# A change to a kernel

A Trainium2 kernel in Tile for eight cores. Each change is traced through the code before it is run; then its result is given, and at the end why.

## The reference

~~~python
import math
import jax, jax.numpy as jnp
from jax import lax
import numpy as np
D_MODEL = 2048
BATCH = 1
SEQ = 256
DEPTH = 1
N_META = 16
N_HEADS = 8
N_KV_HEADS = 2
HEAD_DIM = 128
ATTN_WIDTH = N_HEADS * HEAD_DIM
KV_WIDTH = N_KV_HEADS * HEAD_DIM
N_IDX_HEADS = 16
IDX_DIM = 64
TOPK_MAX = 256
CONV_WIDTH = D_MODEL // 2
CONV_K = 3
D_FF = 5632
ROPE_THETA = 500000.0
ROT_DIV = 4
Q_BLOCK = 128
EPS = 1e-6
kernel_name = "hybrid_dsa_shortconv_macaron_block"
SPLITS = [ATTN_WIDTH, KV_WIDTH, KV_WIDTH, N_IDX_HEADS * IDX_DIM, IDX_DIM, N_IDX_HEADS,
          CONV_WIDTH, CONV_WIDTH, CONV_WIDTH, D_MODEL, D_MODEL]
IN_COLS = int(sum(SPLITS))
SPLIT_POINTS = [int(v) for v in np.cumsum(SPLITS)[:-1]]
def rms_norm(x, g):
    xf = x.astype(jnp.float32)
    y = xf * lax.rsqrt(jnp.mean(xf * xf, axis=-1, keepdims=True) + EPS)
    return (y * g.astype(jnp.float32)).astype(x.dtype)
def swiglu(x, w_gate, w_up, w_down):
    return (jax.nn.silu(x @ w_gate) * (x @ w_up)) @ w_down
def rope_tables(n_pos, rot_dim):
    inv = ROPE_THETA ** (-jnp.arange(0, rot_dim, 2, dtype=jnp.float32) / rot_dim)
    ang = jnp.arange(n_pos, dtype=jnp.float32)[:, None] * inv[None, :]
    return jnp.cos(ang), jnp.sin(ang)
def partial_rope(x, cos, sin):
    half = cos.shape[-1]
    rot = 2 * half
    x1 = x[..., :half].astype(jnp.float32)
    x2 = x[..., half:rot].astype(jnp.float32)
    c = cos[None, :, None, :]
    s = sin[None, :, None, :]
    r1 = (x1 * c - x2 * s).astype(x.dtype)
    r2 = (x2 * c + x1 * s).astype(x.dtype)
    return jnp.concatenate([r1, r2, x[..., rot:]], axis=-1)
def causal_depthwise_conv(x, w, b):
    y = lax.conv_general_dilated(
        x, w[:, None, :].astype(x.dtype), window_strides=(1,),
        padding=[(CONV_K - 1, 0)], dimension_numbers=('NWC', 'WIO', 'NWC'),
        feature_group_count=x.shape[-1])
    return y + b.astype(x.dtype)
def dsa_sparse_attention(q, k, v, q_idx, k_idx, w_idx, k_sel):
    B, T = q.shape[0], q.shape[1]
    n_blk = -(-T // Q_BLOCK)
    Tp = n_blk * Q_BLOCK
    pad = Tp - T
    rep = N_HEADS // N_KV_HEADS
    def to_blocks(a):
        a = jnp.pad(a, [(0, 0), (0, pad)] + [(0, 0)] * (a.ndim - 2))
        return jnp.moveaxis(a.reshape((B, n_blk, Q_BLOCK) + a.shape[2:]), 1, 0)
    qpos = jnp.arange(Tp, dtype=jnp.int32).reshape(n_blk, Q_BLOCK)
    kpos = jnp.arange(T, dtype=jnp.int32)
    def block(args):
        qb, qib, wb, pb = args
        causal = kpos[None, :] <= pb[:, None]
        dots = jnp.einsum('bqhd,bsd->bqhs', qib, k_idx)
        isc = jnp.einsum('bqhs,bqh->bqs', jax.nn.relu(dots), wb).astype(jnp.float32)
        isc = jnp.where(causal[None], isc, -jnp.inf)
        _, sel = lax.top_k(isc, k_sel)
        valid = sel <= pb[None, :, None]
        ks = jax.vmap(lambda a, i: a[i])(k, sel)
        vs = jax.vmap(lambda a, i: a[i])(v, sel)
        qg = qb.reshape(B, Q_BLOCK, N_KV_HEADS, rep, HEAD_DIM)
        s = jnp.einsum('bqgrd,bqkgd->bqgrk', qg, ks).astype(jnp.float32) * (HEAD_DIM ** -0.5)
        s = jnp.where(valid[:, :, None, None, :], s, -jnp.inf)
        p = jax.nn.softmax(s, axis=-1).astype(vs.dtype)
        o = jnp.einsum('bqgrk,bqkgd->bqgrd', p, vs)
        return o.reshape(B, Q_BLOCK, ATTN_WIDTH)
    out = lax.map(block, (to_blocks(q), to_blocks(q_idx), to_blocks(w_idx), qpos))
    out = jnp.moveaxis(out, 0, 1).reshape(B, Tp, ATTN_WIDTH)[:, :T]
    return out
def setup_float32(seed: int = 0) -> dict:
    key = jax.random.key(0)
    ks = jax.random.split(key, 20)
    f32 = jnp.float32
    def w(k, shape, fan_in):
        return jax.random.normal(k, shape, f32) * (fan_in ** -0.5)
    def gain(k, shape):
        return 1.0 + 0.02 * jax.random.normal(k, shape, f32)
    L = DEPTH
    return {
        "x": jax.random.normal(ks[0], (BATCH, SEQ, D_MODEL), f32),
        "meta_tokens": jax.random.normal(ks[1], (N_META, D_MODEL), f32),
        "ffn1_norm_g": gain(ks[2], (L, D_MODEL)),
        "ffn1_w_gate": w(ks[3], (L, D_MODEL, D_FF), D_MODEL),
        "ffn1_w_up": w(ks[4], (L, D_MODEL, D_FF), D_MODEL),
        "ffn1_w_down": w(ks[5], (L, D_FF, D_MODEL), D_FF),
        "mix_norm_g": gain(ks[6], (L, D_MODEL)),
        "w_in": w(ks[7], (L, D_MODEL, IN_COLS), D_MODEL),
        "q_norm_g": gain(ks[8], (L, HEAD_DIM)),
        "k_norm_g": gain(ks[9], (L, HEAD_DIM)),
        "conv_w": w(ks[10], (L, CONV_K, CONV_WIDTH), CONV_K),
        "conv_b": 0.01 * jax.random.normal(ks[11], (L, CONV_WIDTH), f32),
        "w_attn_branch": w(ks[12], (L, ATTN_WIDTH, D_MODEL), ATTN_WIDTH),
        "w_conv_branch": w(ks[13], (L, CONV_WIDTH, D_MODEL), CONV_WIDTH),
        "w_out": w(ks[14], (L, D_MODEL, D_MODEL), D_MODEL),
        "ffn2_norm_g": gain(ks[15], (L, D_MODEL)),
        "ffn2_w_gate": w(ks[16], (L, D_MODEL, D_FF), D_MODEL),
        "ffn2_w_up": w(ks[17], (L, D_MODEL, D_FF), D_MODEL),
        "ffn2_w_down": w(ks[18], (L, D_FF, D_MODEL), D_FF),
    }
def reference_float32(x, meta_tokens, ffn1_norm_g, ffn1_w_gate, ffn1_w_up, ffn1_w_down,
              mix_norm_g, w_in, q_norm_g, k_norm_g, conv_w, conv_b,
              w_attn_branch, w_conv_branch, w_out,
              ffn2_norm_g, ffn2_w_gate, ffn2_w_up, ffn2_w_down):
    B, S, D = x.shape
    meta = jnp.broadcast_to(meta_tokens[None].astype(x.dtype), (B, N_META, D))
    h = jnp.concatenate([meta, x], axis=1)
    T = h.shape[1]
    k_sel = min(TOPK_MAX, S // 4)
    cos_a, sin_a = rope_tables(T, HEAD_DIM // ROT_DIV)
    cos_i, sin_i = rope_tables(T, IDX_DIM // ROT_DIV)
    for l in range(DEPTH):
        u = rms_norm(h, ffn1_norm_g[l])
        h = h + 0.5 * swiglu(u, ffn1_w_gate[l], ffn1_w_up[l], ffn1_w_down[l])
        u = rms_norm(h, mix_norm_g[l])
        z = u @ w_in[l]
        q, k, v, qi, ki, wi, xc, gate_b, gate_c, ga, gc = jnp.split(z, SPLIT_POINTS, axis=-1)
        q = partial_rope(rms_norm(q.reshape(B, T, N_HEADS, HEAD_DIM), q_norm_g[l]), cos_a, sin_a)
        k = partial_rope(rms_norm(k.reshape(B, T, N_KV_HEADS, HEAD_DIM), k_norm_g[l]), cos_a, sin_a)
        v = v.reshape(B, T, N_KV_HEADS, HEAD_DIM)
        qi = partial_rope(qi.reshape(B, T, N_IDX_HEADS, IDX_DIM), cos_i, sin_i)
        ki = partial_rope(ki.reshape(B, T, 1, IDX_DIM), cos_i, sin_i)[:, :, 0]
        y_attn = dsa_sparse_attention(q, k, v, qi, ki, wi, k_sel) @ w_attn_branch[l]
        y_conv = (gate_b * causal_depthwise_conv(gate_c * xc, conv_w[l], conv_b[l])) @ w_conv_branch[l]
        merged = jax.nn.sigmoid(ga) * y_attn + jax.nn.sigmoid(gc) * y_conv
        h = h + merged @ w_out[l]
        u = rms_norm(h, ffn2_norm_g[l])
        h = h + 0.5 * swiglu(u, ffn2_w_gate[l], ffn2_w_up[l], ffn2_w_down[l])
    return h[:, N_META:]
_drawn_inputs = setup_float32
def setup_float32(seed=0):
    import zlib
    import numpy as np
    out = dict(_drawn_inputs(seed))
    spreads = {}
    factors = {'ffn1_norm_g': 4.243,
     'q_norm_g': 84.061,
     'k_norm_g': 27.85,
     'conv_b': 48.138,
     'ffn2_norm_g': 7.819}
    for name, (base, spread) in spreads.items():
        noise = np.random.default_rng([zlib.crc32(name.encode()), seed]).standard_normal(out[name].shape)
        drawn = base * np.exp(spread * noise) if base else spread * noise
        out[name] = __import__('jax').numpy.asarray(drawn.astype(out[name].dtype))
    for name, factor in factors.items():
        out[name] = (out[name] * factor).astype(out[name].dtype)
    return out
def setup_inputs():
    return {k: jnp.asarray(v).astype(jnp.bfloat16) for k, v in setup_float32(0).items()}
def reference(**inputs):
    out = reference_float32(**{k: v.astype(jnp.float32) for k, v in inputs.items()})
    return jax.tree.map(lambda v: v.astype(jnp.bfloat16), out)
~~~

## The kernel

This version passes the check below. Parts that the changes do not touch are left out, as marked.

~~~python
import ml_dtypes
import numpy as np
import concourse.bass as bass
import concourse.tile as tile
from concourse import mybir
BF = mybir.dt.bfloat16
FH = mybir.dt.float16
F32 = mybir.dt.float32
EN = mybir.EngineType
RSQRT = mybir.ActivationFunctionType.Abs_reciprocal_sqrt
ACT = mybir.ActivationFunctionType
ALU = mybir.AluOpType
AX = mybir.AxisListType
ALLC = ("core_a", "core_b", "hbm")
T = 272
NM = 16
NT = 256
EPS = 1e-6
BIG = -1e30
SQ = 32768.0
REP = -3e38
def input_shard_spec():
# ... lines 23 to 37 left out
def _rope(rot_dim):
    inv = np.float32(500000.0) ** (-np.arange(0, rot_dim, 2, dtype=np.float32) / np.float32(rot_dim))
    ang = np.arange(T, dtype=np.float32)[:, None] * inv[None, :].astype(np.float32)
    return np.cos(ang).T, np.sin(ang).T
def _rope_block(dim, copies):
    c, s = _rope(dim // 4)
    half = c.shape[0]
    cos = np.ones((dim, T), np.float32)
    sin = np.zeros((dim, T), np.float32)
    rot = np.zeros((dim, dim), np.float32)
    cos[:half], cos[half : 2 * half] = c, c
    sin[:half], sin[half : 2 * half] = s, s
    for m in range(half):
        rot[m + half, m] = -1.0
        rot[m, m + half] = 1.0
    return np.tile(cos, (copies, 1)), np.tile(sin, (copies, 1)), np.kron(np.eye(copies, dtype=np.float32), rot)
def _tables():
# ... lines 55 to 63 left out
    for c in range(8):
# ... lines 65 to 73 left out
        pcf.append(np.tile(np.array([[kk, 1.0 - kk, EPS * (EPS * kk + 1.0 - kk), SQ * (EPS * kk + 1.0 - kk)]], np.float32), (128, 1)))
    bf = np.float16
    return common.astype(bf), np.concatenate(percore, 0).astype(bf), np.concatenate(pcf, 0)
def kernel(tc: tile.TileContext, ins: dict, outs: list) -> None:
# ... lines 78 to 80 left out
    CW, PW = common_np.shape[1], percore_np.shape[1]
# ... lines 82 to 85 left out
    SYNC = mybir.DependencyInfo(mybir.DependencyClass.Sync, mybir.DependencyReason.DATA)
    x = ins["x"][0, :, :]
    out = outs[0][0, :, :]
    w_in = ins["w_in"][0, :, :]
    pid_sp = nc.sync.partition_id()
    pid_dve = nc.vector.partition_id()
    with (
        tc.tile_pool(name="wts", bufs=1) as wp,
        tc.tile_pool(name="act", bufs=1) as ap_,
        tc.tile_pool(name="tmp", bufs=2) as tp,
        tc.psum_pool(name="psum", bufs=1) as pp,
        tc.manual_schedule(engines={EN.PE, EN.Activation, EN.DVE, EN.Pool}),
    ):
        def sb(shape, dt, name, tag=None):
            return ap_.tile(shape, dt, name=name, tag=tag or name)
        def tmp(shape, dt, name, tag=None, bufs=None):
            kw = {} if bufs is None else {"bufs": bufs}
            return tp.tile(shape, dt, name=name, tag=tag or name, **kw)
        def ps(name, dt=F32, bank=0):
            return pp.tile([128, 512 if dt == F32 else 1024], dt, name=name, tag=f"b{bank}")
        hist = []
        window = [6]
        def wdma(o, i, after=None):
            d = nc.sync.dma_start(out=o, in_=i)
            if len(hist) >= window[0]:
                tc.add_manual_dep(d.ins, hist[-window[0]].ins.name, SYNC, reason="weight stream window")
            if after is not None:
                tc.add_manual_dep(d.ins, after.ins.name, SYNC, reason="weight stream gate")
            hist.append(d)
            return d
        mm = nc.tensor.matmul
# ... lines 117 to 119 left out
        identb = sb([128, 128], BF, "identb")
# ... lines 121 to 135 left out
        def x_rest():
            nc.sync.dma_start(out=xa[:, 1024:2048], in_=x[0:128, 1024:2048])
            nc.sync.dma_start(out=xb[:, 1024:2048], in_=x[128:256, 1024:2048])
# ... lines 139 to 144 left out
        cosK, sinK, rotK, cmask = pct[:, 0:272], pct[:, 272:544], pct[:, 544:672], pct[:, 672:944]
        def small_loads():
            g.dma_start(out=vr[0:2, :], in_=ins["mix_norm_g"][0, :].rearrange("(k p) -> k p", p=128))
            g.dma_start(out=vr[2:4, :], in_=ins["ffn2_norm_g"][0, :].rearrange("(k p) -> k p", p=128))
            g.dma_start(out=vr[4:5, :], in_=ins["q_norm_g"][:, :])
            g.dma_start(out=vr[5:6, :], in_=ins["k_norm_g"][:, :])
            g.dma_start(out=vr[6:9, :], in_=ins["conv_w"][0, :, :])
            g.dma_start(out=vr[9:10, :], in_=ins["conv_b"][:, :])
            nc.sync.dma_start(out=xs_m[:], in_=ins["meta_tokens"][:, bass.ds(pid_sp * 256, 256)])
            nc.sync.dma_start(out=xs[:], in_=x[:, bass.ds(pid_sp * 256, 256)].rearrange("(a p) c -> p a c", p=128))
            nc.sync.dma_start(out=pct[:], in_=percore_d[bass.ds(pid_sp * 128, 128), :])
            nc.sync.dma_start(out=pcf[:], in_=pcf_d[bass.ds(pid_sp * 128, 128), :])
            nc.sync.dma_start(out=com[:], in_=common_d[:, :])
        def gu_a(f, atag, after=None, mid=None):
            ws = ins[f + "_w_gate"][0, :, :], ins[f + "_w_up"][0, :, :]
            wA = []
            for i in range(4):
                t = wp.tile([128, 4, 2, 256], BF, name=f"{f}A{i}", tag=f"{atag}{i}")
                for s, w in enumerate(ws):
                    wdma(t[:, :, s, :], w[i * 512 : (i + 1) * 512, 0:256].rearrange("(k p) c -> p k c", p=128), after)
                if i == 0 and mid is not None:
                    mid()
                wA.append(t)
            return wA
        def gu_b(f, i, after=None):
            ws = ins[f + "_w_gate"][0, :, :], ins[f + "_w_up"][0, :, :]
            t = wp.tile([128, 4, 2, 448], BF, name=f"{f}B{i}", tag=f"wB{i}")
            for s, w in enumerate(ws):
                for kk in range(2):
                    r0 = i * 512 + kk * 256
                    wdma(t[:, 2 * kk : 2 * kk + 2, s, :], w[r0 : r0 + 256, 256:704].rearrange("(k p) c -> p k c", p=128), after)
            return t
        def half_tile(f, wB):
            wC = ap_.tile([128, 16, 2, 64], BF, name=f"{f}C", tag="kv_all")
            for i in range(4):
                g.tensor_copy(wC[:, 4 * i : 4 * i + 4, :, :], wB[i][:, :, :, 384:448])
            return wC
# ... lines 182 to 185 left out
        for j in range(6):
            n = 128 if j < 5 else 64
            t = wp.tile([128, 2048], BF, name=f"wd1_{j}", tag=f"wd{j}")
            if n < 128:
                g.memset(t[n:128, :], 0.0)
            for c in range(0, 2048, 1024):
                wdma(t[0:n, c : c + 1024], ins["ffn1_w_down"][0, j * 128 : j * 128 + n, c : c + 1024])
            wd1.append(t)
        def win_tile(name, lo, width, tag, after=None):
            n = 16 * 128 // width
            ts = []
            for i in range(0, 16, n):
                t = wp.tile([128, n, width], BF, name=f"{name}{i}", tag=tag[len(ts)])
                for h in range(0, n, n // 2):
                    r0 = (i + h) * 128
                    wdma(t[:, h : h + n // 2, :], w_in[r0 : r0 + n * 64, bass.ds(lo, width)].rearrange("(k p) c -> p k c", p=128), after)
                ts.append(t)
            return lambda k, c0: ts[k // n][:, k % n, c0 : c0 + 128]
        w_kvt = wp.tile([128, 16, 128], BF, name="w_kv", tag="wi1")
        w_kv = lambda k, c0: w_kvt[:, k, :]
        hi4 = pid_sp >> 2
        kva = (1 - hi4) * (1024 + 128 * pid_sp) + hi4 * 2560
        kvb0 = kva + (1 - hi4) * 64
        kva = nc.s_assert_within(kva, 1024, 2560)
        kvb = nc.s_assert_within(kvb0, 1024, 2560)
        for s, lo in enumerate((kva, kvb)):
            wdma(w_kvt[:, :, s * 64 : (s + 1) * 64], w_in[:, bass.ds(lo, 64)].rearrange("(k p) c -> p k c", p=128))
        w_qi = win_tile("w_qi", 1536 + pid_sp * 128, 128, ["wi0"])
        w_wi = wp.tile([128, 16, 16], BF, name="w_wi")
        wdma(w_wi[:], w_in[:, 2624:2640].rearrange("(k p) c -> p k c", p=128))
        w_q = win_tile("w_q", pid_sp * 128, 128, ["wi2"])
        warm = sb([128, 512], BF, "warm", "kv_all")
# ... lines 218 to 238 left out
        def preload(f):
            nc.scalar.activation(dummy[:], epsc[0:1, :], f)
# ... lines 241 to 263 left out
        def groupA(k0):
            for k in range(k0, k0 + 2):
                for s in range(2):
                    for jj in range(2):
                        mm(pA[2 * jj + s][:, 0:T], w1A[k // 4][:, k % 4, s, jj * 128 : (jj + 1) * 128], xT[:, k, :], start=k == 0, stop=k == 15)
# ... lines 269 to 287 left out
        def swiglu(pg, pu, rg, ru, o, n, N):
            g1 = tmp([128, T], F32, "g1")
            u1 = tmp([128, T], F32, "u1")
            s1 = tmp([128, T], F32, "s1")
            nc.vector.tensor_tensor(g1[:n, :N], pg, rg, ALU.mult)
            nc.scalar.activation(s1[:n, :N], g1[:n, :N], ACT.Silu)
            nc.vector.tensor_tensor(u1[:n, :N], pu, ru, ALU.mult)
            nc.vector.tensor_tensor(o, s1[:n, :N], u1[:n, :N], ALU.mult)
        w1B_ = lambda k, s, c: w1B[k // 4][:, k % 4, s, c : c + 128]
        def gu1(name, bank, s, c):
            p_ = ps(name, bank=bank)
            for k in range(16):
                mm(p_[:, 0:T], w1B_(k, s, c), xT[:, k, :], start=k == 0, stop=k == 15)
            return p_
# ... lines 302 to 337 left out
        rotKg = sb([128, 128], FH, "rotKg")
        g.tensor_scalar(rotKg[:], rotK, gke[:], None, ALU.mult)
        cosAg = sb([128, NT], FH, "cosAg")
        g.tensor_scalar(cosAg[:], cosA, gqs[:], None, ALU.mult)
        cosKg = sb([128, T], FH, "cosKg")
        g.tensor_scalar(cosKg[:], cosK, gke[:], None, ALU.mult)
        id2 = sb([128, 128], FH, "id2")
        g.tensor_scalar(id2[:], ident, 2.0, None, ALU.mult)
        def keep_warm(n, bank):
            fb = ps("fill", bank=bank)
            for _ in range(n):
                mm(fb[:, 0:NT], ident, cosA, start=True, stop=True)
        rs_srcs = sb([128, 2, 8, T], FH, "rs_src", "xT")
        rs_src = [rs_srcs[:, j] for j in range(2)]
# ... lines 352 to 354 left out
        qi_in = sb([128, 8, 32], FH, "qi_in")
        q_in = sb([128, 8, 32], FH, "q_in")
        kv_all = sb([128, 8, T], FH, "kv_all")
        conv_all = sb([128, 8, NT], FH, "conv_all", "s4a")
        o_all = sb([128, 8, NT], FH, "o_all", "s4b")
# ... lines 360 to 362 left out
        with tc.collective(replica_groups=groups, shared_outs=so, sems=14) as cc:
            sems = list(cc.sems)
            def send(dst, src, repeat=None, rearrange=None):
                r = sems.pop()
                inc = cc.remote_dma_broadcast_einops(dst, src, remote_sem=r, repeat=repeat, rearrange=rearrange)
                cc.wait_inc(r, inc, acquire=[dst])
            AG, A2A = "R p f -> S p R f", "R p S f -> S p R f"
            TH = (slice(0, 144), slice(144, 272))
            def down_mm(j, S, pd, kts, c):
                m = 2 * S + j
                for kt in kts:
                    mm(pd[:, c], wd1[kt][:, m * 128 : (m + 1) * 128], hid[:, kt, c], start=kt == 0, stop=kt == 4)
            def down_out(j, S, pd, c, i):
                if i % 2:
                    f = nc.scalar.activation(rs_src[j][:, S, c], pd[:, c], ACT.Copy, scale=0.5)
                else:
                    f = nc.vector.tensor_scalar(rs_src[j][:, S, c], pd[:, c], 0.5, None, ALU.mult)
                return f
            dn = [3]
            def down(j, S, c=slice(0, T), i=1):
                pd = ps(f"pd{2 * S + j}_{c.start}", bank=(4, 0, 3, 1, 2)[dn[0] % 5])
                dn[0] += 1
                down_mm(j, S, pd, (0, 1, 2, 3, 5, 4), c)
                return down_out(j, S, pd, c, i)
            ssp = ps("ssp", bank=5)
            sqs, hgs = [], []
            def reduce_h1(j, h, bank):
                red = ps(f"red{j}{h}", bank=bank)
                cs = slice(j * 128, (j + 1) * 128)
                c = slice(0, T) if h is None else TH[h]
                if h != 1:
                    mm(red[:, 0:16], xs_m[:, cs], identb[0:16, 0:16], start=True, stop=False, skip_group_check=True)
                for a in range(2):
                    if h is None or h == a:
                        mm(red[:, 16 + 128 * a : 144 + 128 * a], xs[:, a, cs], identb[:], start=h == 1, stop=False, skip_group_check=True)
                for r in range(8):
                    mm(red[:, c], ident, rsr[j][:, r, c], start=False, stop=r == 7, skip_group_check=True)
                hg = tmp([128, T], FH, "hg")
                hgs.append(nc.scalar.activation(hg[:, c], red[:, c], ACT.Copy, scale=vT[:, 16 + j : 17 + j]))
                send(h1all[j][:, :, c], hg[:, c], repeat=AG)
                sq = sb([128, T], BF, f"sq{j}{h}")
                nc.scalar.activation(sq[:, c], red[:, c], ACT.Square)
                nc.vector.tensor_copy(h1f[:, j, c], red[:, c])
                sqs.append((sq, c))
            pds = [ps(f"pd{2 * S}", bank=(4, 0, 3)[S]) for S in range(3)]
            full = slice(0, T)
            for S in range(3):
# ... lines 410 to 413 left out
            for S in range(3, 8):
                down(0, S, full, S)
            send(rsr[0][:], rs_src[0], rearrange=A2A)
            after = down(1, 0, TH[0], 1)
            w_xc = win_tile("w_xc", 2640 + pid_sp * 128, 128, ["wi3"], after)
            for S in range(1, 8):
                down(1, S, TH[0], 1)
            send(rsr[1][:, :, TH[0]], rs_src[1][:, :, TH[0]], rearrange=A2A)
            for S in range(2):
                down(1, S, TH[1], S)
            reduce_h1(0, None, 6)
            for S in range(2, 8):
                down(1, S, TH[1], S)
            send(rsr[1][:, :, TH[1]], rs_src[1][:, :, TH[1]], rearrange=A2A)
            zt = {}
            plan = {}
            def zbank(bank, *items):
                first = True
                for name, N, t0, w, c0 in items:
                    o = 0 if first else 256
                    plan[name] = (bank, o, N, t0, w, c0, first)
                    zt[name] = bank[:, o : o + N]
                    first = False
            def project(name, js, Rs=range(8), hs=(None,)):
                bank, o, N, t0, w, c0, first = plan[name]
                for j in js:
                    for h in hs:
                        lo, hi = (t0, t0 + N) if h is None else (max(t0, TH[h].start), TH[h].stop)
                        for R in Rs:
                            f = mm(
                                bank[:, o + lo - t0 : o + hi - t0], w(2 * R + j, c0), h1all[j][:, R, lo:hi],
                                start=first and j == 0 and R == 0, stop=j == 1 and R == 7 and h != 0, skip_group_check=True,
                            )
                return f
            zbank(ps("z_kv", bank=1), ("kv", T, 0, w_kv, 0))
            zbank(ps("z_qi", bank=0), ("qi", NT, 16, w_qi, 0))
            zbank(ps("z_xc", bank=2), ("xc", 258, 14, w_xc, 0))
            after = hgs[0]
            w_gc = win_tile("w_gc", 4688 + pid_sp * 128, 128, ["wi4"], after)
            window[0] = 3
            w_ga = win_tile("w_ga", 5712 + pid_sp * 256, 256, ["wA0", "wA1"], after)
            zbank(ps("z_gc", bank=3), ("gc", 258, 14, w_gc, 0))
            zbank(ps("z_qga", bank=4), ("q", NT, 16, w_q, 0), ("ga0", NT, 16, w_ga, 0))
            h1owns = sb([128, 2, 8, 4, 32], FH, "h1own", "a4")
            h1own = [h1owns[:, j] for j in range(2)]
            def own_rows(j):
                src = h1all[j][:, :, bass.ds(pid_dve * 32 + 16, 32)]
                for rep in range(4):
                    nc.vector.tensor_copy(h1own[j][:, :, rep, :], src)
            for nm in ("kv", "qi"):
                project(nm, (0,))
            own_rows(0)
            reduce_h1(1, 0, 7)
            project("q", (0,))
            project("xc", (0,))
            reduce_h1(1, 1, 6)
            preload(RSQRT)
            project("gc", (0,))
            project("kv", (1,), hs=(0,))
            for i, (sq, c) in enumerate(sqs):
                mm(ssp[0:1, c], onesc[:], sq[:, c], start=i == 0, stop=i == 2, skip_group_check=True)
            ss = tmp([1, 2, T], BF, "ss")
            nc.vector.tensor_copy(ss[:, 0, :], ssp[0:1, 0:T])
            nc.vector.tensor_tensor(ss[:, 1, :], ssp[0:1, 0:T], ss[:, 0, :], ALU.subtract)
            send(ss_all[:], ss[:], repeat="R p a f -> S (R p) a f")
            project("qi", (1,), hs=(0,))
            project("q", (1,), hs=(0,))
            project("xc", (1,), hs=(0,))
            after = project("kv", (1,), range(1), hs=(1,))
            w_gb = win_tile("w_gb", 3664 + pid_sp * 128, 128, ["wi5"], after)
            project("kv", (1,), range(1, 8), hs=(1,))
            own_rows(1)
            Zk = sb([128, T], FH, "Zk")
            nc.vector.tensor_copy(Zk[:], zt["kv"])
            sqk = sb([128, T], BF, "sqk")
            nc.scalar.activation(sqk[:], Zk[:], ACT.Square)
            t1k = tmp([128, T], F32, "rt1", "g1")
            g.tensor_tensor(t1k[:], Zk[:], cosKg[:], ALU.mult)
            project("qi", (1,), hs=(1,))
            rp2 = ps("rp_k", bank=6)
            mm(rp2[:, 0:T], rotKg[:], Zk[:], start=True, stop=True)
            rp3 = ps("rp_k2", bank=5)
            mm(rp3[:, 0:T], onesK[:], sqk[:], start=True, stop=False)
            for a in range(2):
                mm(rp3[:, 0:T], coefK[:], ss_all[:, a, :], start=False, stop=a == 1)
            Zi = sb([128, NT], FH, "Zi")
            nc.scalar.copy(Zi[:], zt["qi"])
            t1i = tmp([128, T], F32, "rt1", "g1")
            g.tensor_tensor(t1i[:, :NT], Zi[:], cosI, ALU.mult)
            rp = ps("rp_i", bank=7)
            mm(rp[:, 0:NT], rotI, Zi[:], start=True, stop=True)
            project("q", (1,), hs=(1,))
            rk = tmp([128, T], F32, "rk", "s1")
            nc.scalar.activation(rk[:], rp3[:, 0:T], RSQRT, bias=pcf[:, 2:3], scale=1.0 / SQ)
            t2 = tmp([128, T], F32, "rt2", "u1")
            nc.vector.tensor_tensor(t2[:], rp2[:, 0:T], sinK, ALU.mult)
            nc.vector.tensor_tensor(t1k[:], t1k[:], t2[:], ALU.add)
            kv_s = sb([128, T], FH, "kv_s")
            nc.vector.tensor_tensor(kv_s[:], t1k[:], rk[:], ALU.mult)
            send(kv_all[:], kv_s[:], repeat=AG)
            t2 = tmp([128, T], F32, "rt2", "u1")
            nc.vector.tensor_tensor(t2[:, :NT], rp[:, 0:NT], sinI, ALU.mult)
            qi_s = sb([128, 8, 32], FH, "qi_s")
            qi_last = nc.vector.tensor_tensor(qi_s[:].rearrange("p a b -> p (a b)"), t1i[:, :NT], t2[:, :NT], ALU.add)
            send(qi_in[:], qi_s[:], rearrange=A2A)
            wps = ps("wps", bank=1)
# ... lines 520 to 524 left out
                w_sb[:], wps[:, 0:16].rearrange("p (g i q) -> p g i q", g=2, i=4),
                maskI.unsqueeze(1).unsqueeze(3).to_broadcast([128, 2, 4, 2]), ALU.mult,
            )
            wsel = sb([128, 2, 2], F32, "wsel")
            nc.vector.tensor_reduce(wsel[:], w_sb[:].rearrange("p g i q -> p g q i"), AX.X, ALU.add)
            after = qi_last
            window[0] = 5
            w_gv = win_tile("w_gv", 7760 + pid_sp * 256, 256, ["wA2", "wA3"], after)
            wcb = wp.tile([128, 8, 256], BF, name="wcb", tag="wd0")
            for h in range(2):
                wdma(wcb[:, 4 * h : 4 * h + 4, :], ins["w_conv_branch"][0, h * 512 : h * 512 + 512, :].rearrange("(k p) c -> p k c", p=128), after)
            wab = wp.tile([128, 8, 256], BF, name="wab", tag="wd1")
            for h in range(2):
                wdma(wab[:, 4 * h : 4 * h + 4, :], ins["w_attn_branch"][0, h * 512 : h * 512 + 512, :].rearrange("(k p) c -> p k c", p=128))
            wo = [wp.tile([128, 8, 256], BF, name=f"wo{i}", tag=f"wd{2 + i}") for i in range(2)]
            for i in range(2):
                for h in range(2):
                    r0 = i * 1024 + h * 512
                    wdma(wo[i][:, 4 * h : 4 * h + 4, :], ins["w_out"][0, r0 : r0 + 512, :].rearrange("(k p) c -> p k c", p=128))
            selw = sb([128, 4, 128], FH, "selw")
            for i in range(4):
                nc.vector.tensor_scalar(selw[:, i, :], sel, wsel[:, i // 2, i % 2 : i % 2 + 1], None, ALU.mult)
            Zq = sb([128, NT], FH, "Zq")
            nc.scalar.copy(Zq[:], zt["q"])
            sqq = sb([128, NT], BF, "sqq")
            nc.scalar.activation(sqq[:], Zq[:], ACT.Square)
            t1q = tmp([128, T], F32, "rt1", "g1")
            g.tensor_tensor(t1q[:, :NT], Zq[:], cosAg[:], ALU.mult)
            project("ga0", (0,), range(0, 5))
            rpq = ps("rp_q", bank=7)
            mm(rpq[:, 0:NT], rotAg[:], Zq[:], start=True, stop=True, skip_group_check=True)
            mm(rpq[:, NT : 2 * NT], ones128[:], sqq[:], start=False, stop=False, skip_group_check=True)
            for a in range(2):
                mm(rpq[:, NT : 2 * NT], epsq[:], ss_all[:, a, 16:T], start=False, stop=a == 1, skip_group_check=True)
            project("xc", (1,), hs=(1,))
            project("ga0", (0,), range(5, 8))
            rpqs = tmp([128, T], F32, "rpqs", "u1")
            nc.scalar.copy(rpqs[:, :NT], rpq[:, 0:NT])
            rq = tmp([128, T], F32, "rk", "s1")
            nc.scalar.activation(rq[:, :NT], rpq[:, NT : 2 * NT], RSQRT, bias=eps2[:], scale=1.0 / SQ)
            t2 = tmp([128, T], F32, "rt2", "u1")
            g.tensor_tensor(t2[:, :NT], rpqs[:, :NT], sinA, ALU.mult)
            g.tensor_tensor(t1q[:, :NT], t1q[:, :NT], t2[:, :NT], ALU.add)
            q_s = sb([128, 8, 32], FH, "q_s")
            g.tensor_tensor(q_s[:].rearrange("p a b -> p (a b)"), t1q[:, :NT], rq[:, :NT], ALU.mult)
            project("gc", (1,), range(0, 3))
            rls = []
            for i in range(4):
                gg, qq = i // 2, i % 2
                dp = ps(f"dots{i}", bank=(6, 1, 0, 5)[i])
                mm(dp[:, 0:T], qi_in[64 * qq : 64 * qq + 64, 4 * gg : 4 * gg + 4, :], kv_all[64 * qq : 64 * qq + 64, 4, :], start=True, stop=True)
                rl = sb([128, T], FH, f"rl{i}")
                if i % 2:
                    nc.scalar.activation(rl[:], dp[:, 0:T], ACT.Relu)
                else:
                    nc.vector.tensor_scalar(rl[:], dp[:, 0:T], 0.0, None, ALU.max)
                rls.append(rl)
            send(q_in[:], q_s[:], rearrange=A2A)
            project("gc", (1,), range(3, 8))
            iscp = ps("iscp", bank=7)
            for i in range(4):
                mm(iscp[:, 0:T], selw[:, i, :], rls[i][:], start=i == 0, stop=i == 3)
            mps = ps("mps", bank=6)
            for a in range(2):
                mm(mps[:, 0:T], ones8[:], ss_all[:, a, :], start=a == 0, stop=a == 1)
            r2 = sb([128, T], F32, "r2")
            nc.scalar.activation(r2[:], mps[:, 0:T], RSQRT, bias=epsc[:])
            r2q = sb([128, T], F32, "r2q")
            nc.scalar.activation(r2q[:], r2[:], ACT.Square)
            r2x = r2[:, 16:T]
            preload(ACT.Tanh)
            work = sb([128, T], F32, "work")
            nc.vector.scalar_tensor_tensor(work[:], cmask, BIG, iscp[:, 0:T], ALU.mult, ALU.add)
            for it in range(8):
                m8 = tmp([128, 8], F32, "m8")
                nc.vector.max(out=m8[:], in_=work[:])
                nc.vector.match_replace(out=work[:], in_to_replace=m8[:], in_values=work[:], imm_value=REP)
            mb = sb([128, T], F32, "mb")
            nc.vector.scalar_tensor_tensor(mb[:], work[:], -2e38, cmask, ALU.is_gt, ALU.max)
            project("ga0", (1,))
            zbank(ps("z_gab", bank=0), ("ga1", NT, 16, w_ga, 128), ("gb", NT, 16, w_gb, 0))
            project("ga1", (0, 1))
            sps = []
            for gg in range(2):
                sp_ = ps(f"sc{gg}", bank=6 + gg)
                mm(sp_[:, 0:T], q_in[:, 4 * gg : 4 * gg + 4, :], kv_all[:, gg, :], start=True, stop=True)
                sps.append(sp_)
            xcs = tmp([128, T], F32, "xcs", "g1")
            nc.scalar.copy(xcs[:, 0:258], zt["xc"])
            gcs = tmp([128, T], F32, "gcs", "g1")
            nc.scalar.copy(gcs[:, 0:258], zt["gc"])
            g.tensor_tensor(xcs[:, 0:258], xcs[:, 0:258], gcs[:, 0:258], ALU.mult)
            g.tensor_tensor(xcs[:, 0:258], xcs[:, 0:258], r2q[:, 14:T], ALU.mult)
            vsb = []
            for gg in range(2):
                vp = ps(f"vp{gg}", FH, bank=2 + gg)
                va = sb([128, 2, 128], FH, f"va{gg}")
                vb = sb([16, 128], FH, f"vb{gg}")
                for kt in range(3):
                    n = 128 if kt < 2 else 16
                    nc.tensor.transpose(vp[0:n, kt * 128 : (kt + 1) * 128], kv_all[:, 2 + gg, kt * 128 : kt * 128 + n], ident)
                nc.scalar.copy(va[:], vp[:, 0:256].rearrange("p (a b) -> p a b", a=2))
# ... lines 627 to 637 left out
            zms = {}
            def gate_in(nm):
                zc = tmp([128, T], F32, "zc")
                nc.scalar.copy(zc[:, 0:NT], zt[nm])
                zm = tmp([128, T], F32, "zm")
                g.tensor_tensor(zm[:, 0:NT], zc[:, 0:NT], r2x, ALU.mult)
                zms[nm] = zm
            def gate_out(nm):
                th = sb([128, NT], FH, f"th_{nm}")
                nc.scalar.activation(th[:], zms[nm][:, 0:NT], ACT.Tanh, scale=0.5)
                gates[nm] = th
            project("gb", (0, 1))
            cgs = tmp([128, T], F32, "cgs", "u1")
            nc.scalar.copy(cgs[:, 0:NT], zt["gb"])
            cg = tmp([128, T], F32, "cg", "s1")
            g.tensor_tensor(cg[:, 0:NT], cgs[:, 0:NT], r2x, ALU.mult)
            conv_s = sb([128, NT], FH, "conv_s")
            g.tensor_tensor(conv_s[:], cy[:, 0:NT], cg[:, 0:NT], ALU.mult)
            send(conv_all[:], conv_s[:], repeat=AG)
            gate_in("ga0")
            gate_in("ga1")
            zbank(ps("z_gv", bank=1), ("gv0", NT, 16, w_gv, 0), ("gv1", NT, 16, w_gv, 128))
            project("gv0", (0, 1))
            project("gv1", (0, 1))
            o_s = sb([128, 8, 32], FH, "o_s")
            Ps, smes, dgs = [], [], []
            for gg in range(2):
                sm = tmp([128, T], F32, "sm")
                nc.vector.scalar_tensor_tensor(sm[:], mb[:], BIG, sps[gg][:, 0:T], ALU.mult, ALU.add)
                nb = tmp([128, 1], F32, "nb")
                nc.vector.tensor_reduce(nb[:], sm[:], AX.X, ALU.max, negate=True)
                P = tmp([128, T], FH, "P")
                sme = tmp([128, 1], F32, "sme")
                nc.scalar.activation(P[:], sm[:], ACT.Exp, bias=nb[:], accum_out=sme[:])
                Ps.append(P)
                smes.append(sme)
            for gg in range(2):
                rs_ = tmp([128, 1], F32, "rs_")
                nc.vector.reciprocal(rs_[:], smes[gg][:])
                dg = tmp([128, 128], FH, "dgp")
                nc.vector.tensor_scalar(dg[:], ident, rs_[:], None, ALU.mult)
                dgs.append(dg)
            PTs = []
            tpb = ps("ptb", bank=4)
            for gg in range(2):
                tp_ = ps(f"ptp{gg}", bank=(5, 0)[gg])
                PTa = sb([128, 2, 128], FH, f"PTa{gg}")
                PTb = sb([16, 128], FH, f"PTb{gg}")
                for kt in range(3):
                    n = 128 if kt < 2 else 16
                    o_ = tp_[0:n, kt * 128 : (kt + 1) * 128] if kt < 2 else tpb[0:16, gg * 128 : gg * 128 + 128]
                    mm(o_, Ps[gg][:, kt * 128 : kt * 128 + n], dgs[gg][:], start=True, stop=True)
                nc.scalar.copy(PTa[:], tp_[:, 0:256].rearrange("p (a b) -> p a b", a=2))
                nc.vector.tensor_copy(PTb[:], tpb[0:16, gg * 128 : gg * 128 + 128])
                PTs.append((PTa, PTb))
            gate_out("ga0")
            gate_out("ga1")
            for gg in range(2):
# ... lines 696 to 718 left out
            def conv_mm(m):
                yp = ps(f"yc{m}", bank=2 + m)
                for h in range(8):
                    mm(yp[:, 0:NT], wcb[:, h, m * 128 : (m + 1) * 128], conv_all[:, h, :], start=h == 0, stop=h == 7)
                tv = tmp([128, T], F32, "tv", "zc")
                nc.scalar.copy(tv[:, 0:NT], yp[:, 0:NT])
                g.tensor_tensor(yc[:, m, :], gates[f"gv{m}"][:], tv[:, 0:NT], ALU.mult)
            for m in range(2):
                conv_mm(m)
            def attn_mm(m):
                yp = ps(f"ya{m}", bank=(5, 0)[m])
                for h in range(8):
                    mm(yp[:, 0:NT], wab[:, h, m * 128 : (m + 1) * 128], o_all[:, :, h * 32 : (h + 1) * 32], start=h == 0, stop=h == 7)
                t1_ = tmp([128, T], F32, "mt", "zc")
                nc.vector.scalar_tensor_tensor(t1_[:, 0:NT], gates[f"ga{m}"][:], 1.0, yp[:, 0:NT], ALU.add, ALU.mult)
                mg = tmp([128, NT], FH, "mg", "sq")
                f = nc.vector.tensor_tensor(mg[:], t1_[:, 0:NT], yc[:, m, :], ALU.add)
                send(mg_all[m][:], mg[:], repeat=AG)
                return f
# ... lines 738 to 742 left out
        hid2 = [wp.tile([128 if j < 5 else 64, 8, NT], FH, name=f"hid2_{j}", tag=f"wA{j}" if j < 4 else f"wi{j}") for j in range(6)]
# ... lines 744 to 746 left out
        with tc.collective(replica_groups=groups, shared_outs=so2, sems=12) as cc:
            sems = list(cc.sems)
            def send(dst, src, repeat=None, rearrange=None):
                r = sems.pop()
                inc = cc.remote_dma_broadcast_einops(dst, src, remote_sem=r, repeat=repeat, rearrange=rearrange)
                cc.wait_inc(r, inc, acquire=[dst])
# ... lines 753 to 761 left out
            for m in range(2):
                hg = tmp([128, NT], FH, "hg")
                hg_last = nc.vector.scalar_tensor_tensor(hg[:], wps_[m][:, 0:NT], hgn[:, m : m + 1], h1g[:, m, :], ALU.mult, ALU.add)
                send(h2all[m][:], hg[:], repeat=AG)
                nc.vector.scalar_tensor_tensor(h2f[:, m, :], wps_[m][:, 0:NT], 0.5, h1f[:, m, 16:T], ALU.mult, ALU.add)
                sq = tmp([128, NT], BF, "sq")
                nc.scalar.activation(sq[:], h2f[:, m, :], ACT.Square)
                mm(ssp2[0:1, 0:NT], onesc[:], sq[:], start=m == 0, stop=m == 1)
                g.tensor_copy(h2b[:, m, :], h2f[:, m, :])
            ss = tmp([1, 2, T], BF, "ss")
            nc.vector.tensor_copy(ss[:, 0, 0:NT], ssp2[0:1, 0:NT])
            nc.vector.tensor_tensor(ss[:, 1, 0:NT], ssp2[0:1, 0:NT], ss[:, 0, 0:NT], ALU.subtract)
            send(ss_all2[:, :, 0:NT], ss[:, :, 0:NT], repeat="R p a f -> S (R p) a f")
            w2B.extend(gu_b("ffn2", i, hg_last) for i in range(2, 4))
            wd2 = []
            wdr = ins["ffn2_w_down"][0, :, :].rearrange("(r f) c -> f r c", r=8)
            for j in range(6):
                n = 128 if j < 5 else 64
                t = wp.tile([n, 8, 256], BF, name=f"wd2_{j}", tag=f"wd{j}")
                for h in range(2):
                    wdma(t[:, 4 * h : 4 * h + 4, :], wdr[j * 128 : j * 128 + n, 4 * h : 4 * h + 4, :])
                wd2.append(t)
            w2C = half_tile("ffn2", w2B)
            banks = [ps(f"f2_{j}", bank=j) for j in range(6)]
            def gu2(jt, pieces):
                bank = banks[jt]
                for R in range(8):
                    for piece in pieces:
                        k = 2 * R + piece
                        rhs = h2all[piece][:, R, :]
                        st = piece == 0 and R == 0
                        en = piece == 1 and R == 7
                        if jt < 2:
                            wt = w2A[k // 4][:, k % 4, :, jt * 128 : (jt + 1) * 128]
                        elif jt < 5:
                            wt = w2B[k // 4][:, k % 4, :, (jt - 2) * 128 : (jt - 1) * 128]
                        else:
                            mm(bank[:, 0:NT], w2C[:, k, :, :], rhs, start=st, stop=en)
                            continue
                        mm(bank[:, 0:NT], wt[:, 0, :], rhs, start=st, stop=en, skip_group_check=True)
                        mm(bank[:, NT : 2 * NT], wt[:, 1, :], rhs, start=False, stop=en, skip_group_check=True)
            def gu2_out(jt):
                b = banks[jt]
                n = 128 if jt < 5 else 64
                hs = tmp([128, NT], FH, "hs", "hg")
                if jt < 5:
                    swiglu(b[:, 0:NT], b[:, NT : 2 * NT], r3[:], r3[:], hs[:], 128, NT)
                else:
                    swiglu(b[0:64, 0:NT], b[64:128, 0:NT], r3[0:64, :], r3[64:128, :], hs[0:64, :], 64, NT)
                send(hid2[jt][:], hs[0:n, :], repeat=AG)
# ... lines 812 to 825 left out
            for tt in range(2):
                ts_ = slice(tt * 128, (tt + 1) * 128)
                for h in range(1 + tt):
                    N = NT // (1 + tt)
# ... lines 830 to 843 left out
~~~

## The check

Each version is built for the chip and then run in the instruction-level simulator with its race detector on. The run must end, and the outputs must be finite and agree with the reference within bounds. A version can fail by a data race, a semaphore race, a deadlock, NaN or inf, wrong values, a read of memory that it has not written, or a refusal by the build. The simulator fills memory that was never written with NaN and refuses most reads of bytes that still belong to an earlier tile. Tile gives a tile its slot at its first write; tiles of one tag take their slots in the order in which the code first writes them, while other ready work may be reordered; a deadlock over slots is found when the kernel is built.

## Change 1, to the kernel above

~~~diff
--- before.py
+++ after.py
@@ -198,7 +198,8 @@
                 t = wp.tile([128, n, width], BF, name=f"{name}{i}", tag=tag[len(ts)])
                 for h in range(0, n, n // 2):
                     r0 = (i + h) * 128
-                    wdma(t[:, h : h + n // 2, :], w_in[r0 : r0 + n * 64, bass.ds(lo, width)].rearrange("(k p) c -> p k c", p=128), after)
+                    gate = after[2 * len(ts) + (h > 0)] if isinstance(after, list) else after
+                    wdma(t[:, h : h + n // 2, :], w_in[r0 : r0 + n * 64, bass.ds(lo, width)].rearrange("(k p) c -> p k c", p=128), gate)
                 ts.append(t)
             return lambda k, c0: ts[k // n][:, k % n, c0 : c0 + 128]
         w_kvt = wp.tile([128, 16, 128], BF, name="w_kv", tag="wi1")
@@ -341,6 +342,8 @@
         g.tensor_scalar(cosAg[:], cosA, gqs[:], None, ALU.mult)
         cosKg = sb([128, T], FH, "cosKg")
         g.tensor_scalar(cosKg[:], cosK, gke[:], None, ALU.mult)
+        bigI = sb([128, 128], BF, "bigI")
+        g.tensor_scalar(bigI[:], identb[:], BIG, None, ALU.mult)
         id2 = sb([128, 128], FH, "id2")
         g.tensor_scalar(id2[:], ident, 2.0, None, ALU.mult)
         def keep_warm(n, bank):
@@ -386,6 +389,7 @@
                 return down_out(j, S, pd, c, i)
             ssp = ps("ssp", bank=5)
             sqs, hgs = [], []
+            sq0, sq1 = (sb([128, T], BF, f"sq{j}") for j in range(2))
             def reduce_h1(j, h, bank):
                 red = ps(f"red{j}{h}", bank=bank)
                 cs = slice(j * 128, (j + 1) * 128)
@@ -400,7 +404,7 @@
                 hg = tmp([128, T], FH, "hg")
                 hgs.append(nc.scalar.activation(hg[:, c], red[:, c], ACT.Copy, scale=vT[:, 16 + j : 17 + j]))
                 send(h1all[j][:, :, c], hg[:, c], repeat=AG)
-                sq = sb([128, T], BF, f"sq{j}{h}")
+                sq = sq1 if j else sq0
                 nc.scalar.activation(sq[:, c], red[:, c], ACT.Square)
                 nc.vector.tensor_copy(h1f[:, j, c], red[:, c])
                 sqs.append((sq, c))
@@ -419,10 +423,8 @@
             for S in range(1, 8):
                 down(1, S, TH[0], 1)
             send(rsr[1][:, :, TH[0]], rs_src[1][:, :, TH[0]], rearrange=A2A)
-            for S in range(2):
-                down(1, S, TH[1], S)
             reduce_h1(0, None, 6)
-            for S in range(2, 8):
+            for S in range(8):
                 down(1, S, TH[1], S)
             send(rsr[1][:, :, TH[1]], rs_src[1][:, :, TH[1]], rearrange=A2A)
             zt = {}
@@ -448,43 +450,36 @@
             zbank(ps("z_kv", bank=1), ("kv", T, 0, w_kv, 0))
             zbank(ps("z_qi", bank=0), ("qi", NT, 16, w_qi, 0))
             zbank(ps("z_xc", bank=2), ("xc", 258, 14, w_xc, 0))
-            after = hgs[0]
-            w_gc = win_tile("w_gc", 4688 + pid_sp * 128, 128, ["wi4"], after)
-            window[0] = 3
-            w_ga = win_tile("w_ga", 5712 + pid_sp * 256, 256, ["wA0", "wA1"], after)
-            zbank(ps("z_gc", bank=3), ("gc", 258, 14, w_gc, 0))
-            zbank(ps("z_qga", bank=4), ("q", NT, 16, w_q, 0), ("ga0", NT, 16, w_ga, 0))
+            zbank(ps("z_q", bank=4), ("q", NT, 16, w_q, 0))
             h1owns = sb([128, 2, 8, 4, 32], FH, "h1own", "a4")
             h1own = [h1owns[:, j] for j in range(2)]
             def own_rows(j):
                 src = h1all[j][:, :, bass.ds(pid_dve * 32 + 16, 32)]
                 for rep in range(4):
                     nc.vector.tensor_copy(h1own[j][:, :, rep, :], src)
-            for nm in ("kv", "qi"):
-                project(nm, (0,))
-            own_rows(0)
             reduce_h1(1, 0, 7)
-            project("q", (0,))
-            project("xc", (0,))
+            project("kv", (0,))
             reduce_h1(1, 1, 6)
             preload(RSQRT)
-            project("gc", (0,))
-            project("kv", (1,), hs=(0,))
+            own_rows(0)
+            w_gc = win_tile("w_gc", 4688 + pid_sp * 128, 128, ["wi4"], [hgs[0], hgs[2]])
+            window[0] = 3
+            zbank(ps("z_gc", bank=3), ("gc", 258, 14, w_gc, 0))
+            project("qi", (0,))
+            project("q", (0,))
             for i, (sq, c) in enumerate(sqs):
                 mm(ssp[0:1, c], onesc[:], sq[:, c], start=i == 0, stop=i == 2, skip_group_check=True)
             ss = tmp([1, 2, T], BF, "ss")
             nc.vector.tensor_copy(ss[:, 0, :], ssp[0:1, 0:T])
             nc.vector.tensor_tensor(ss[:, 1, :], ssp[0:1, 0:T], ss[:, 0, :], ALU.subtract)
             send(ss_all[:], ss[:], repeat="R p a f -> S (R p) a f")
+            project("kv", (1,), hs=(0,))
             project("qi", (1,), hs=(0,))
-            project("q", (1,), hs=(0,))
-            project("xc", (1,), hs=(0,))
-            after = project("kv", (1,), range(1), hs=(1,))
-            w_gb = win_tile("w_gb", 3664 + pid_sp * 128, 128, ["wi5"], after)
-            project("kv", (1,), range(1, 8), hs=(1,))
-            own_rows(1)
+            project("kv", (1,), hs=(1,))
+            project("qi", (1,), hs=(1,))
             Zk = sb([128, T], FH, "Zk")
             nc.vector.tensor_copy(Zk[:], zt["kv"])
+            own_rows(1)
             sqk = sb([128, T], BF, "sqk")
             nc.scalar.activation(sqk[:], Zk[:], ACT.Square)
             t1k = tmp([128, T], F32, "rt1", "g1")
@@ -502,7 +497,7 @@
             g.tensor_tensor(t1i[:, :NT], Zi[:], cosI, ALU.mult)
             rp = ps("rp_i", bank=7)
             mm(rp[:, 0:NT], rotI, Zi[:], start=True, stop=True)
-            project("q", (1,), hs=(1,))
+            project("q", (1,))
             rk = tmp([128, T], F32, "rk", "s1")
             nc.scalar.activation(rk[:], rp3[:, 0:T], RSQRT, bias=pcf[:, 2:3], scale=1.0 / SQ)
             t2 = tmp([128, T], F32, "rt2", "u1")
@@ -528,6 +523,8 @@
             wsel = sb([128, 2, 2], F32, "wsel")
             nc.vector.tensor_reduce(wsel[:], w_sb[:].rearrange("p g i q -> p g q i"), AX.X, ALU.add)
             after = qi_last
+            w_ga = win_tile("w_ga", 5712 + pid_sp * 256, 256, ["wA0", "wA1"], [hgs[2], hgs[2], after, after])
+            w_gb = win_tile("w_gb", 3664 + pid_sp * 128, 128, ["wi5"], after)
             window[0] = 5
             w_gv = win_tile("w_gv", 7760 + pid_sp * 256, 256, ["wA2", "wA3"], after)
             wcb = wp.tile([128, 8, 256], BF, name="wcb", tag="wd0")
@@ -550,14 +547,12 @@
             nc.scalar.activation(sqq[:], Zq[:], ACT.Square)
             t1q = tmp([128, T], F32, "rt1", "g1")
             g.tensor_tensor(t1q[:, :NT], Zq[:], cosAg[:], ALU.mult)
-            project("ga0", (0,), range(0, 5))
+            project("xc", (0,))
             rpq = ps("rp_q", bank=7)
             mm(rpq[:, 0:NT], rotAg[:], Zq[:], start=True, stop=True, skip_group_check=True)
             mm(rpq[:, NT : 2 * NT], ones128[:], sqq[:], start=False, stop=False, skip_group_check=True)
             for a in range(2):
                 mm(rpq[:, NT : 2 * NT], epsq[:], ss_all[:, a, 16:T], start=False, stop=a == 1, skip_group_check=True)
-            project("xc", (1,), hs=(1,))
-            project("ga0", (0,), range(5, 8))
             rpqs = tmp([128, T], F32, "rpqs", "u1")
             nc.scalar.copy(rpqs[:, :NT], rpq[:, 0:NT])
             rq = tmp([128, T], F32, "rk", "s1")
@@ -567,7 +562,7 @@
             g.tensor_tensor(t1q[:, :NT], t1q[:, :NT], t2[:, :NT], ALU.add)
             q_s = sb([128, 8, 32], FH, "q_s")
             g.tensor_tensor(q_s[:].rearrange("p a b -> p (a b)"), t1q[:, :NT], rq[:, :NT], ALU.mult)
-            project("gc", (1,), range(0, 3))
+            project("xc", (1,), range(0, 3))
             rls = []
             for i in range(4):
                 gg, qq = i // 2, i % 2
@@ -580,7 +575,7 @@
                     nc.vector.tensor_scalar(rl[:], dp[:, 0:T], 0.0, None, ALU.max)
                 rls.append(rl)
             send(q_in[:], q_s[:], rearrange=A2A)
-            project("gc", (1,), range(3, 8))
+            project("xc", (1,), range(3, 8))
             iscp = ps("iscp", bank=7)
             for i in range(4):
                 mm(iscp[:, 0:T], selw[:, i, :], rls[i][:], start=i == 0, stop=i == 3)
@@ -600,14 +595,17 @@
                 nc.vector.max(out=m8[:], in_=work[:])
                 nc.vector.match_replace(out=work[:], in_to_replace=m8[:], in_values=work[:], imm_value=REP)
             mb = sb([128, T], F32, "mb")
-            nc.vector.scalar_tensor_tensor(mb[:], work[:], -2e38, cmask, ALU.is_gt, ALU.max)
-            project("ga0", (1,))
+            nc.vector.tensor_scalar(mb[:], work[:], -2e38, BIG, ALU.is_gt, ALU.mult)
+            project("gc", (0, 1))
+            zbank(ps("z_ga", bank=1), ("ga0", NT, 16, w_ga, 0))
+            project("ga0", (0, 1))
             zbank(ps("z_gab", bank=0), ("ga1", NT, 16, w_ga, 128), ("gb", NT, 16, w_gb, 0))
             project("ga1", (0, 1))
             sps = []
             for gg in range(2):
                 sp_ = ps(f"sc{gg}", bank=6 + gg)
-                mm(sp_[:, 0:T], q_in[:, 4 * gg : 4 * gg + 4, :], kv_all[:, gg, :], start=True, stop=True)
+                mm(sp_[:, 0:T], q_in[:, 4 * gg : 4 * gg + 4, :], kv_all[:, gg, :], start=True, stop=False)
+                mm(sp_[:, 0:T], bigI[:], cmask, start=False, stop=True)
                 sps.append(sp_)
             xcs = tmp([128, T], F32, "xcs", "g1")
             nc.scalar.copy(xcs[:, 0:258], zt["xc"])
@@ -656,19 +654,18 @@
             send(conv_all[:], conv_s[:], repeat=AG)
             gate_in("ga0")
             gate_in("ga1")
-            zbank(ps("z_gv", bank=1), ("gv0", NT, 16, w_gv, 0), ("gv1", NT, 16, w_gv, 128))
+            zbank(ps("z_gv", bank=4), ("gv0", NT, 16, w_gv, 0), ("gv1", NT, 16, w_gv, 128))
             project("gv0", (0, 1))
             project("gv1", (0, 1))
             o_s = sb([128, 8, 32], FH, "o_s")
             Ps, smes, dgs = [], [], []
             for gg in range(2):
                 sm = tmp([128, T], F32, "sm")
-                nc.vector.scalar_tensor_tensor(sm[:], mb[:], BIG, sps[gg][:, 0:T], ALU.mult, ALU.add)
                 nb = tmp([128, 1], F32, "nb")
-                nc.vector.tensor_reduce(nb[:], sm[:], AX.X, ALU.max, negate=True)
+                nc.vector.tensor_tensor_reduce(sm[:], mb[:], sps[gg][:, 0:T], -1.0, 3e38, ALU.add, ALU.min, nb[:])
                 P = tmp([128, T], FH, "P")
                 sme = tmp([128, 1], F32, "sme")
-                nc.scalar.activation(P[:], sm[:], ACT.Exp, bias=nb[:], accum_out=sme[:])
+                nc.scalar.activation(P[:], sm[:], ACT.Exp, bias=nb[:], scale=-1.0, accum_out=sme[:])
                 Ps.append(P)
                 smes.append(sme)
             for gg in range(2):
@@ -678,7 +675,7 @@
                 nc.vector.tensor_scalar(dg[:], ident, rs_[:], None, ALU.mult)
                 dgs.append(dg)
             PTs = []
-            tpb = ps("ptb", bank=4)
+            tpb = ps("ptb", bank=1)
             for gg in range(2):
                 tp_ = ps(f"ptp{gg}", bank=(5, 0)[gg])
                 PTa = sb([128, 2, 128], FH, f"PTa{gg}")
@@ -766,6 +763,7 @@
                 nc.vector.scalar_tensor_tensor(h2f[:, m, :], wps_[m][:, 0:NT], 0.5, h1f[:, m, 16:T], ALU.mult, ALU.add)
                 sq = tmp([128, NT], BF, "sq")
                 nc.scalar.activation(sq[:], h2f[:, m, :], ACT.Square)
+                keep_warm(3 + 3 * m, 4)
                 mm(ssp2[0:1, 0:NT], onesc[:], sq[:], start=m == 0, stop=m == 1)
                 g.tensor_copy(h2b[:, m, :], h2f[:, m, :])
             ss = tmp([1, 2, T], BF, "ss")
@@ -782,6 +780,7 @@
                     wdma(t[:, 4 * h : 4 * h + 4, :], wdr[j * 128 : j * 128 + n, 4 * h : 4 * h + 4, :])
                 wd2.append(t)
             w2C = half_tile("ffn2", w2B)
+            keep_warm(6, 4)
             banks = [ps(f"f2_{j}", bank=j) for j in range(6)]
             def gu2(jt, pieces):
                 bank = banks[jt]
~~~

### Trace

1. The diff, in order.
   - `win_tile`: `after` may be a list, indexed `2 * len(ts) + (h > 0)`.
   - New SBUF tile `bigI` [128,128] BF, written by Pool.
   - `sq0, sq1` (two BF tiles) replace three `sq{j}{h}` tiles.
   - `reduce_h1(0, None, 6)` moves ahead of all `down(1, S, TH[1], S)`.
   - The projection block is reordered: z_q alone in bank 4, z_gc later, kv/qi/q/xc/gc calls moved, `own_rows` moved, w_gc gated by a list.
   - `project("q", (1,))` runs whole. w_ga and w_gb are issued later. xc takes the slots of ga0 and gc between the rope matmuls and dots.
   - `mb` becomes a tensor_scalar. gc and ga0 are projected afterwards, with ga0 in bank 1.
   - The scores gain a second matmul, `bigI` by `cmask`.
   - z_gv moves to bank 4 and ptb to bank 1. A `tensor_tensor_reduce` replaces two DVE instructions, and Exp gets `scale=-1.0`.
   - `keep_warm` on bank 4 is added in the second collective.

2. List gates. For width 128, n = 16 and h = 0, 8, so the indices are 0, 1 into `[hgs[0], hgs[2]]`. For width 256, n = 8 with two tiles and h = 0, 4, so the indices are 0, 1, 2, 3 into four entries. `hgs` gets one entry per `reduce_h1`. Both calls stand after the third `reduce_h1`, so `hgs[2]` exists. `win_tile` takes `after` as a parameter, and all edges point backward. No cycle is added.

3. `bigI`. Pool reads `identb`, writes SBUF and touches no PSUM. -1e30 fits BF. The writer of `identb` is on a line left out, but `reduce_h1` also uses it. Is a BF stationary operand with an FH moving one acceptable? `mm(yp[:, 0:NT], wcb[...], conv_all[:, h, :], ...)` pairs printed BF with printed FH in the version that passes, and `bigI` with `cmask` is the same pairing.

4. `sq1`. The trips write columns 0:144 and then 144:272, and the ssp matmuls read `sq[:, c]` with the same `c`. No unwritten column is read. SBUF falls from 3 × 544 to 2 × 544 + 256 bytes per partition for these tiles.

5. `reduce_h1(0, None, 6)` earlier. It waits for rsr[0], which every core sent before `down(1, 0, TH[0], 1)`. Its bank 6 is outside the down rotation (4, 0, 3, 1, 2). Sends pop in the old order: rsr0, rsr1 first half, h1all0, rsr1 second half, h1all1 twice, ss. Semaphores still pair across cores.

6. The projections: each name should cover j = 0 and j = 1 once over its columns.
   - kv: `(0,)` whole, `(1,)` h 0, `(1,)` h 1. Once each.
   - q: `(0,)` whole, then `project("q", (1,))` whole. Once each.
   - xc: `(0,)`, then `(1,)` R 0..2 and R 3..7. Once each.
   - gc, ga0, ga1, gb, gv0, gv1: `(0, 1)`. Once each.
   - qi: `project("qi", (0,))`, `project("qi", (1,), hs=(0,))`, and the added `project("qi", (1,), hs=(1,))` before `Zk`.

   Is the older `project("qi", (1,), hs=(1,))`, after `g.tensor_tensor(t1k[:], Zk[:], cosKg[:], ALU.mult)`, still there? The hunk `-448,43 +450,36` ends with `t1k = tmp(...)`, old line 490, new 485. The next hunk begins at old 502, new 497, with `g.tensor_tensor(t1i[:, :NT], ...)`. The eleven lines between, old 491 to 501, are unchanged: the t1k product, that `project("qi", ...)`, five lines of rp2/rp3 and their first matmuls, the loop's matmul, Zi, its copy and t1i. The old call stays, so the call runs twice.

7. What the second run does. With h = 1, `lo, hi` = max(16, 144), 272, so bank 0 columns 128 to 255 are written. `start=first and j == 0 and R == 0` is False because j is 1. The first trip is R = 0 with weight 1, a middle trip R = 4 with weight 9, the last R = 7 with weight 15. By the Trainium skill's PSUM page, a matmul without the first flag adds wherever the written bit is set, and the earlier stop flag has no effect. The bits are set by the start matmul of j = 0 and the matmuls after it, and no start in bank 0 comes between. Every j = 1 term of these columns is therefore added a second time. `skip_group_check=True` also turns off the group check.

8. Does anything overwrite or read before the repeat? `nc.scalar.copy(Zi[:], zt["qi"])` follows it in the code, so `Zi` takes a + 2b in columns 128..255 instead of a + b. These are tokens 144..271, half the queries. `Zi` is roped into `qi_s`, sent to `qi_in`, and enters the dots and `iscp`. The index has no norm that could absorb this, and a + 2b is not a multiple of a + b, so the ranking changes. For halves of equal size the cosine is 3 / sqrt(10), about 0.95, so a sizeable share of the 64 chosen keys differs.

9. Effect on the output. The gains 84.061 and 27.85 make the softmax close to one-hot, so a lost or added top key replaces a head's whole output. That goes through `wab`, `wo` and an FFN with gain 7.819. Rows of the second half should move well past rounding.

10. Masking. Selected entries of `work` are REP, so `mb` is 0; others get -1e30. The matmul adds -1e30 × `cmask`. Sums reach -2e30, finite. With `sm` = -(mb + s) and its minimum in `nb`, Exp gives exp(s - max). Only one tensor input is in PSUM, which the skill's PSUM page allows on VectorE.

11. Banks. z_ga in bank 1 follows the relu of dots1; ptb in bank 1 follows `gate_in("ga0")`; z_gv in bank 4 follows the copy to `Zq`. Lines 696 to 718 and 753 to 761 are left out, so their use of bank 4 stays open and carries no verdict.

12. Weighing. The doubled qi accumulation is certain on every schedule, finite and ordered, so it raises no race or stall. The open bank 4 question is only possible. The forecast is wrong values, with some chance that the bounds absorb the changed selection.

Verdict before the run: it gives wrong values (chance of passing: 9 in 100).

### Result

The version gave wrong values.

~~~text
AssertionError: relative error 6.320452e-02 > 2e-2
assert 0.06320451787389744 < 0.02
~~~

## Trying a fix

Steps 6 to 8 found it: the second project("qi", (1,), hs=(1,)) doubles the j = 1 sum in z_qi columns 128 to 255, so the indexer ranks wrong keys. That fits the relative error 0.0632 against the limit 0.02. One of the two calls has to go.

~~~diff
--- before.py
+++ after.py
@@ -485,5 +485,4 @@
             t1k = tmp([128, T], F32, "rt1", "g1")
             g.tensor_tensor(t1k[:], Zk[:], cosKg[:], ALU.mult)
-            project("qi", (1,), hs=(1,))
             rp2 = ps("rp_k", bank=6)
             mm(rp2[:, 0:T], rotKg[:], Zk[:], start=True, stop=True)
~~~

The call that stays is the one the change placed before Zk, so every qi column receives j = 0 and j = 1 once before the copy to Zi. Only Pool, ScalarE and VectorE work stands between the two places, so TensorE's order is kept. No tile, bank or semaphore changes. The remaining risk is a second value fault in the new mask arithmetic or tensor_tensor_reduce, hidden by the first; the recount of both finds none. Chance of passing: 91 in 100.

The patched version passed the check.

The patch cures the fault: with the later call gone, every column of `zt["qi"]` gets each j = 0 and j = 1 term once before the copy to `Zi`, and the values agree within the bounds. It gives up nothing of the change, because the call that the change added ahead of `Zk` stays. The patched version was not run on a chip. The single run passes the masking, gating and bank moves together and proves none of them alone.

## Why change 1 failed

The rule that decides the case is on the Trainium skill's PSUM page: a matmul without the first flag adds wherever the written bit is set, and the last flag ends nothing. Before the change, the second-half call for qi stood at one place only, so each term went in once. By the skill's account a chip would add twice as well and return wrong numbers with no error; this was not run.

The trace in hindsight. Steps 6 to 8 decided it: they counted the `project` calls per name and found the second-half call for qi twice, from hunk ranges 448,43 and 450,36 that leave the later call in unchanged lines. Recounted, old lines 491 to 501 are eleven, and columns 128 to 255 and weights 1, 9 and 15 hold. Step 1 is inexact where it puts xc between the rope matmuls and dots: the last xc call, R 3 to 7, stands after the dots matmuls, in the second slot of gc. The patched version, which differs by one line, passes with the new masking, the `bigI` operands, the moved banks and the bank 4 use that step 11 left open. Steps 8 and 9 guessed at the size of the effect; the message confirms only that it exceeds the bound.

To carry over. When a change reorders accumulating matmuls split by name, chunk and half, list every call per output column, including those in the unchanged lines between hunks, and check that each term is added exactly once before the result is read.
